# A change to a kernel

A Trainium2 kernel in raw Bass. Each change is traced through the code before it is run; then its result is given, and at the end why.

## The inputs

From the reference program:

~~~python
D_MODEL = 1024
BATCH = 1
SEQ = 1024
DEPTH = 2
CHUNK = 64
N_META = 16
Q_BLOCK = 128
A_HEADS = 4
A_DH = 64
A_DV = 2 * A_DH
A_QK = A_HEADS * 2 * A_DH
A_W = A_HEADS * A_DV
B_HEADS = 8
B_DH = 64
B_W = B_HEADS * B_DH
EVEN_W = A_W + B_W
EVEN_SPLITS = (A_QK, A_QK, A_W, A_W, B_W, B_W, B_W, B_W)
EVEN_IN = 2 * A_QK + 2 * A_W + 4 * B_W
C_HEADS = 8
C_NOPE = 128
C_ROPE = 64
C_DV = 128
C_QK = C_NOPE + C_ROPE
Q_LORA = 512
KV_LORA = 256
C_W = C_HEADS * C_DV
ODD_SPLITS = (Q_LORA, KV_LORA, C_ROPE, C_W)
ODD_IN = Q_LORA + KV_LORA + C_ROPE + C_W
ROPE_THETA = 10000.0
LN_EPS = 1e-5
RMS_EPS = 1e-6
ALPHA = (2.0 * DEPTH) ** 0.25
BETA = (8.0 * DEPTH) ** -0.25
N_EVEN = (DEPTH + 1) // 2
N_ODD = DEPTH // 2
kernel_name = "hybrid_diff_stickbreak_mla_streaming"
_drawn_inputs = setup_inputs
def setup_inputs(seed: int = 0) -> dict:
    key = jax.random.key(seed)
    k = jax.random.split(key, 18)
    n = jax.random.normal
    f32 = jnp.float32
    return {
        "x": n(k[0], (BATCH, SEQ, D_MODEL), f32),
        "meta": n(k[1], (N_META, D_MODEL), f32),
        "ln_g": 1.0 + 0.02 * n(k[2], (DEPTH, D_MODEL), f32),
        "ln_b": 0.02 * n(k[3], (DEPTH, D_MODEL), f32),
        "ev_w_in": n(k[4], (N_EVEN, D_MODEL, EVEN_IN), f32) * D_MODEL ** -0.5,
        "ev_w_out": n(k[5], (N_EVEN, EVEN_W, D_MODEL), f32) * (EVEN_W ** -0.5 * BETA),
        "ev_lam_q1": 0.1 * n(k[6], (N_EVEN, A_DH), f32),
        "ev_lam_k1": 0.1 * n(k[7], (N_EVEN, A_DH), f32),
        "ev_lam_q2": 0.1 * n(k[8], (N_EVEN, A_DH), f32),
        "ev_lam_k2": 0.1 * n(k[9], (N_EVEN, A_DH), f32),
        "ev_subln": 1.0 + 0.02 * n(k[10], (N_EVEN, A_DV), f32),
        "od_w_in": n(k[11], (N_ODD, D_MODEL, ODD_IN), f32) * D_MODEL ** -0.5,
        "od_q_norm": 1.0 + 0.02 * n(k[12], (N_ODD, Q_LORA), f32),
        "od_w_uq": n(k[13], (N_ODD, Q_LORA, C_HEADS * C_QK), f32) * Q_LORA ** -0.5,
        "od_kv_norm": 1.0 + 0.02 * n(k[14], (N_ODD, KV_LORA), f32),
        "od_w_ukv": n(k[15], (N_ODD, KV_LORA, C_HEADS * (C_NOPE + C_DV)), f32) * KV_LORA ** -0.5,
        "od_w_out": n(k[16], (N_ODD, C_W, D_MODEL), f32) * (C_W ** -0.5 * BETA),
    }
def setup_inputs(seed=0):
    import zlib
    import numpy as np
    out = dict(_drawn_inputs(seed))
    spreads = {}
    factors = {'meta': 4.227,
     'ev_lam_q1': 64.0,
     'ev_lam_k1': 6.28,
     'ev_lam_q2': 4.479,
     'ev_lam_k2': 8.0,
     'ev_subln': 8.0,
     'od_q_norm': 8.0,
     'od_w_uq': 2.98,
     'od_kv_norm': 8.0}
    for name, (base, spread) in spreads.items():
        noise = np.random.default_rng([zlib.crc32(name.encode()), seed]).standard_normal(out[name].shape)
        drawn = base * np.exp(spread * noise) if base else spread * noise
        out[name] = jnp.asarray(drawn.astype(out[name].dtype))
    for name, factor in factors.items():
        out[name] = (out[name] * factor).astype(out[name].dtype)
    return out
~~~

## The kernel

This version passes the check below. Parts that the changes do not touch are left out, as marked.

~~~python
import concourse.bass as bass
from concourse import mybir
from contextlib import ExitStack
import math
import numpy as np
F32 = mybir.dt.float32
F32R = mybir.dt.float32r
BF16 = mybir.dt.bfloat16
F16 = mybir.dt.float16
ALU = mybir.AluOpType
ACT = mybir.ActivationFunctionType
AX_X = mybir.AxisListType.X
META, SEQ, D = 16, 1024, 1024
TOK = META + SEQ
KD = D // 128
CHUNK = 64
CHUNKS = [(0, 352), (352, 344), (696, 344)]
X_PIECES = [(k0, c0, w) for c0, w in CHUNKS for k0 in (0, KD // 2)]
NB = SEQ // 128
A_UNITS, B_UNITS, HEADS = 4, 4, 8
UNITS = A_UNITS + B_UNITS
DH = 64
# ... lines 23 to 28 left out
QL_T, KVL_T = 4, 2
MASKED = -1.0e30
NRING = 3
SBANKS = 3
META_Q = NB
# ... lines 34 to 42 left out
def query_cols(i):
    return (0, META) if i == META_Q else (META + 128 * i, 128)
def turns_of(blocks):
    if blocks == [META_Q]:
        return [[0]]
    top = blocks[-1] + 1
    return [[0]] + [[a, a + 1] for a in range(1, top, 2)]
def maps_of(kind):
    return 2 if kind == "A" else 1
def merged(*streams):
    placed = []
    for n, (steps, begin, end) in enumerate(streams):
        for k, step in enumerate(steps):
            placed.append((begin + (end - begin) * (k + 0.5) / len(steps), n, k, step))
    return [p[3] for p in sorted(placed, key=lambda p: p[:3])]
def make_plan():
    plan = []
    groups = []
    tsteps = []
    def group_list(layer, u):
        x = [[2 * j, 2 * j + 1] for j in range(NB // 2)]
# ... lines 64 to 71 stand in the diff
        out, late = [], []
        for slot, i in enumerate(groups[gid][4]):
            t = len(tsteps)
            tsteps.append((gid, i, slot))
# ... lines 76 to 80 left out
    def value_steps(gid):
        n = len(turns_of(groups[gid][4]))
        out = [("T", gid, 0)]
        for k in range(1, n):
# ... lines 85 to 99 stand in the diff
                gid = len(groups)
                groups.append(g)
# ... lines 102 to 140 stand in the diff
    plan.extend(proj("cq", 0)[:2])
    plan.append(("OT", 0))
    plan.extend(proj("cq", 0)[2:])
    for j in range(1, QL_T):
# ... lines 145 to 153 left out
        plan.extend(proj("g1", h))
    for kind in ("kn", "vn", "qr", "qn"):
        plan.extend(proj(kind, 0))
    plan.append(("VT", 1, 0))
# ... lines 158 to 171 stand in the diff
         "kn": KVL_T, "vn": KVL_T, "qn": QL_T, "qr": QL_T}
PROJ = [s for s in PLAN if s[0] == "P"]
PTURN = {s: n for n, s in enumerate(PROJ)}
N_CONSTS = 7
TILES = []
for _s in PROJ:
    if _s[1] not in NORMS and _s[3] == 0:
# ... lines 179 to 186 stand in the diff
    for s in items:
        n += bool(good(s))
        out[s] = n
    return out
HI_COUNT = count_before(PROJ, lambda s: s[1] not in NO_HI)
S_CHUNK, _n = {}, 0
S_OWNER = []
# ... lines 194 to 197 left out
S_FREED = [S_OWNER[:n + 1].count(S_OWNER[n]) for n in range(len(S_OWNER))]
# ... lines 199 to 207 left out
T_TURN, RING, _t, _r = {}, {}, 0, 0
# ... lines 209 to 215 left out
        RING[_s[1], _s[2]] = _r
# ... lines 217 to 219 left out
            T_TURN[_s, _k] = _t
            _t += 1
B_GROUPS = [g for g in range(len(GROUPS)) if GROUPS[g][1] == "B"]
GROUP_STEPS = {g: [t for t in range(len(TSTEPS)) if TSTEPS[t][0] == g] for g in range(len(GROUPS))}
# ... lines 224 to 232 stand in the diff
    for at, s in enumerate(PLAN):
        if s[0] == "O":
            start = at + 1
# ... lines 236 to 247 left out
O_AT = {s: n for n, s in enumerate(O_STEPS)}
# ... lines 249 to 251 left out
def square_used(k):
    n_cq = QL_T * len(CHUNKS)
    kind, nt, c, j = ("ncq", QL_T, *divmod(k, QL_T)) if k < n_cq else ("nckv", KVL_T, *divmod(k - n_cq, KVL_T))
    if j == nt - 1:
        return "proj_done", PTURN[("P", kind, 0, c)] + 1
    before = c * (nt - 1) + (0 if kind == "ncq" else len(CHUNKS) * (QL_T - 1))
    return "lsq_used", before + j + 1
def unit_groups(layer, u):
    return [g for g in range(len(GROUPS)) if GROUPS[g][0] == layer and GROUPS[g][2] == u]
def q_scale(u):
    return SCALE64 / SLOPES[u] if u < A_UNITS else 1.0
def last_turn(kind, u):
    return PTURN[("P", kind, u, len(CHUNKS) - 1)]
def trunk_kernel(nc, ht, x, meta, w0, wo0, w1, wuq_n, wuq_r, wukv, wo1, lng, lnb, lam, subln,
                 qnorm, kvnorm, dist, masks, eyeb, rope, out):
    yd = nc.dram_tensor("y_scratch", (2, UNITS, 128, TOK), F32, kind="Internal").ap()
    gd = nc.dram_tensor("gate_scratch", (HEADS, 128, TOK), F32, kind="Internal").ap()
    hd = nc.dram_tensor("h1_scratch", (SEQ, D), F32, kind="Internal").ap()
    ctx = ExitStack()
    with ctx:
        def sem(name):
            return ctx.enter_context(nc.semaphore(name))
        def sb(name, shape, dt, where=ctx):
            return where.enter_context(nc.sbuf_tensor(name, shape, dt))
        big = sb("big", [128, 2, KD, TOK], F32R)
        wraw = sb("wraw", [128, 2, KD * 128], F32)
        wsp = sb("wsp", [128, 2, 2, KD, 128], F32R)
# ... lines 279 to 287 left out
        wok = big[:, :, :, 0:D]
        st = ExitStack()
# ... lines 290 to 292 left out
        gate = sb("gate", [128, TOK], F32, st)
        ot = sb("ot", [128, TOK], F32, st)
        sq = sb("sq", [128, TOK], F32, st)
        otmp = sb("otmp", [64, 256], F32, st)
        distt = sb("distt", [128, TOK], F16, st)
        st2 = ExitStack()
# ... lines 299 to 302 left out
        tb = sb("tb", [128, 2, 2, TOK], F32, st)
        pb = sb("pb", [128, 2, 2, TOK], F32, st)
        st.close()
# ... lines 306 to 313 stand in the diff
        st2.close()
        st2 = ExitStack()
        lraw = sb("lraw", [128, QL_T + KVL_T, TOK], F32, st2)
# ... lines 317 to 319 left out
        st = ExitStack()
# ... lines 321 to 325 left out
        gate1 = sb("gate1", [128, TOK], F32, st)
# ... lines 327 to 329 left out
        ropet = sb("ropet", [128, 2, TOK], F32, st)
        kpe = sb("kpe", [128, TOK], F32R, st)
        rtmp = sb("rtmp", [128, 2, 352], F32, st)
# ... lines 333 to 340 stand in the diff
        st.close()
        bank = [ctx.enter_context(nc.psum_tensor(f"bank{n}", [128, 512], F32)) for n in range(8)]
        PJ, SC, TR, PO = bank[0:2], bank[2:5], bank[5:7], bank[7]
        lat = {"ncq": (0, QL_T, 1), "nckv": (QL_T, KVL_T, 1 + QL_T)}
        L0T = dict(ring=ring, pb=pb, vtok=vtok, vt=vt, gate=gate, ot=ot)
        L1T = dict(ring=ring1, pb=pb1, vtok=vtok1, vt=vt1, gate=gate1, ot=ot1)
        def bufs(layer):
# ... lines 348 to 355 stand in the diff
        def slot(name, n):
            return S[f"{name}_{n % 2}"]
        def arrived(eng, name, n):
            eng.wait_ge(slot(name, n), 16 * (n // 2 + 1))
        def all_arrived(eng, name, count):
            for n in range(max(count - 2, 0), count):
                arrived(eng, name, n)
        block = ctx.enter_context(nc.Block())
        lo_hi = lambda ap: ap.bitcast(F32)
# ... lines 365 to 370 left out
        def w_src(kind, u):
# ... lines 372 to 383 left out
            if kind == "qr":
                return wuq_r[u // 2]
            return wukv[u, 0 if kind == "kn" else 1]
# ... lines 387 to 393 stand in the diff
                while issued[0] <= min(upto, len(WEIGHTS) - 1):
                    n = issued[0]
# ... lines 396 to 402 stand in the diff
                    sp.dma_start(dst, src).then_inc(slot("w_raw", n), 16)
                    issued[0] += 1
            issued = [0]
# ... lines 406 to 409 left out
            sp.dma_start(eyebf[:, :], eyeb).then_inc(S["consts"], 16)
            sp.dma_start(mask[:, :, :], masks).then_inc(S["consts"], 16)
            sp.dma_start(distt[:, :], dist).then_inc(S["consts"], 16)
            sp.dma_start(lamv[:, :, :], lam).then_inc(S["consts"], 16)
            sp.dma_start(rmsg[:, 0:1], subln).then_inc(S["consts"], 16)
            sp.dma_start(rmsg[:, 1:5], qnorm).then_inc(S["consts"], 16)
            sp.dma_start(rmsg[:, 5:7], kvnorm).then_inc(S["consts"], 16)
            weights(1)
            for s in PLAN:
                if s[0] == "P":
                    if s[1] not in NORMS and s[3] == 0:
                        weights(WEIGHT_AT[s[1:3]] + 2)
                    if s == ("P", "cq", 0, 0):
                        sp.wait_ge(S["tr_lo"], T_TURN[("O", 0, NB - 1), 1] + 1)
                        all_arrived(sp, "h_stored", NB)
                        sp.dma_start(ropet[:, :, :], rope).then_inc(S["rope_in"], 16)
# ... lines 426 to 448 stand in the diff
                if s[0] == "O":
# ... lines 450 to 463 stand in the diff
                    src = (hd[128 * b:128 * b + 128, :] if layer else
                           meta[:, :] if b == META_Q else x[128 * b:128 * b + 128, :])
                    sp.dma_start(xr[0:rows, n % 2, :], src).then_inc(slot("res_in", n), 16)
            all_arrived(sp, "h_stored", 2 * NB)
        @block.gpsimd
        def _(pool):
            step = [0]
            def tick(ins):
                step[0] += 1
                ins.then_inc(S["pool_step"], 1)
# ... lines 474 to 478 left out
            nc.gpsimd.affine_select(out=eye[:, :], in_=eye[:, :], compare_op=ALU.not_equal, fill=1.0,
                                    base=0, pattern=[[-1, 128]], channel_multiplier=1)\
                .then_inc(S["const_pool"], 1)
            def split(hi, lo, raw):
                pool.wait_ge(S["pool_step"], tick(nc.gpsimd.tensor_scalar(hi, raw, 1.0, 1.0, ALU.mult, ALU.mult)))
                return nc.gpsimd.tensor_tensor(lo, raw, lo_hi(hi), ALU.subtract)
            def split_weights(upto):
                while split_[0] <= min(upto, len(WEIGHTS) - 1):
                    n = split_[0]
                    kind, u = WEIGHTS[n]
                    arrived(pool, "w_raw", n)
                    if kind in ("wo0", "wo1"):
                        if u == 0:
# ... lines 492 to 500 stand in the diff
            split_ = [0]
            split_weights(0)
            for s in PLAN:
                if s[0] == "P" and s[1] not in NORMS and s[3] == 0:
# ... lines 505 to 514 stand in the diff
                    pool.wait_ge(S["ln_scaled"], n + 1)
                    nc.gpsimd.tensor_tensor(rs[0:rows, n % 2, :], rs[0:rows, n % 2, :], lg[0:rows, 1, :],
                                            ALU.add).then_inc(S["h_ready"], 1)
# ... lines 518 to 520 left out
        def turn_extent(g, k):
            blocks = GROUPS[g][4]
# ... lines 523 to 528 left out
        def v_parts(s, k, part):
            _, layer, u = s
# ... lines 531 to 539 left out
        def _(act):
            A = nc.scalar.activation
# ... lines 542 to 546 left out
            def evacuate(s):
                _, kind, u, c = s
                if kind in NO_HI:
                    return
                turn = PTURN[s]
                c0, w = CHUNKS[c]
                cc = slice(c0, c0 + w)
                src = PJ[turn % 2]
                if kind in ("ncq", "nckv"):
                    t0, nt, _ = lat[kind]
# ... lines 557 to 559 left out
                    for j in range(nt):
# ... lines 561 to 564 left out
                        A(lsq[:, k % 2, 0:w], lraw[:, t0 + j, cc], ACT.Square).then_inc(S["lat_sq"], 1)
                act.wait_ge(S["proj_done"], turn + 1)
# ... lines 567 to 569 left out
                elif kind == "q0":
                    for m in range(2):
                        for z in range(2):
                            ins = A(qst[64 * z:64 * z + 64, m, 0, cc], src[64 * m:64 * m + 64, 0:w],
# ... lines 574 to 580 stand in the diff
                        arrived(act, "g_stored", u - 2)
                    ins = A(gtmp[:, u % 2, cc], src[:, 0:w], ACT.Sigmoid)
                elif kind == "rms0":
# ... lines 584 to 586 left out
                elif kind in ("kpe", "qr"):
                    if turn >= 1:
                        act.wait_ge(S["proj_evac"], turn)
# ... lines 590 to 597 left out
            def turned_v(s):
                _, layer, u = s
# ... lines 600 to 607 left out
            def sigmoids(t, c):
                g, i, slot = TSTEPS[t]
# ... lines 610 to 641 left out
            def turned_weights(g, k):
# ... lines 643 to 645 left out
                if r >= NRING:
                    act.wait_ge(S["pv_done"], r - NRING + 1)
                act.wait_ge(S["tr_done"], t + 1)
                A(R[0:rows, r % NRING, 0, 0:w], TR[t % 2][0:rows, 0:w], ACT.Copy).then_inc(S["tr_hi"], 1)
            def output(g):
                _, kind, _, _, blocks = GROUPS[g]
                if kind != "B":
                    return
                w = META if blocks == [META_Q] else 256
# ... lines 655 to 675 stand in the diff
                act.wait_ge(S["ln_stats"], n + 1)
                A(small[0:rows, o + 14:o + 15], small[0:rows, o + 13:o + 14], ACT.Sqrt, bias=eps[0:rows, 1:2])\
                    .then_inc(S["ln_mid"], 1)
# ... lines 679 to 681 left out
            def store_block(s):
                _, layer, b = s
# ... lines 684 to 687 left out
                dst = out if layer else hd
                act.dma_start(dst[128 * b:128 * b + 128, :], (res1 if layer else res)[:, n % 2, :])\
                    .then_inc(slot("h_stored", NB * layer + b), 16)
            def turned_h(s):
                b = s[2]
                c0, w = query_cols(b)
# ... lines 694 to 717 left out
                    act.wait_ge(S["o_evac"], unit_groups(0, s[1])[-1] + 1)
# ... lines 719 to 734 left out
        def _(dve):
            V = nc.vector
            step = [0]
            def then(ins):
                step[0] += 1
                ins.then_inc(S["dve_step"], 1)
                dve.wait_ge(S["dve_step"], step[0])
# ... lines 742 to 765 left out
            def evacuate(s):
# ... lines 767 to 786 left out
                    ins = V.tensor_copy((vt1 if kind == "vn" else vt)[:, cc], src[:, 0:w])
# ... lines 788 to 816 left out
                elif kind == "qr":
# ... lines 818 to 822 left out
                    for h in range(2):
                        for z in range(2):
                            ins = V.tensor_tensor(qpe[64 * z:64 * z + 64, h, 1, cc], rtmp[64 * h:64 * h + 64, 1, 0:w],
                                                  lo_hi(qpe[64 * h:64 * h + 64, h, 0, cc]), ALU.subtract)
                elif kind == "kn":
                    ins = V.tensor_tensor(kh[:, u % 2, 1, cc], src[:, 0:w], lo_hi(kh[:, u % 2, 0, cc]), ALU.subtract)
                elif kind == "qn":
                    ins = V.tensor_tensor(qh[:, 1, cc], src[:, 0:w], lo_hi(qh[:, 0, cc]), ALU.subtract)
                ins.then_inc(S["proj_evac"], 1)
            def turned_v(s):
                for k in range(3):
                    dve.wait_ge(S["tr_hi"], T_TURN[s, k] + 1)
                    for dst, hi, src in v_parts(s, k, 1):
                        ins = V.tensor_tensor(dst, src, lo_hi(hi), ALU.subtract)
# ... lines 837 to 872 left out
                V.tensor_scalar(nm, mx, -(SLOPES[u] if kind == "A" else SCALE192), None, ALU.mult)\
                    .then_inc(S["max_ready"], 1)
            def weights(t):
                g, i, slot = TSTEPS[t]
                layer, kind, u, head, _ = GROUPS[g]
                n = keys_of(i)
                rows = META if i == META_Q else 128
                st_ = lambda a, b: stat[0:rows, t % 4, a:b]
                P = bufs(layer)["pb"][0:rows, g % 2, slot, :]
                chunks = score_chunks(i)
                if kind != "C":
                    p_free(dve, g)
                if kind == "A":
                    dve.wait_ge(S["exp_done"], MAPS_DONE[t, 1])
                    then(V.reciprocal(st_(12, 14), st_(8, 10)))
                    V.tensor_scalar(P[:, 0:n], tb[0:rows, t % 2, 0, 0:n], st_(12, 13), None, ALU.mult)
                    then(V.tensor_scalar(st_(14, 15), st_(13, 14), small[0:rows, 59:60], None, ALU.mult))
                    V.scalar_tensor_tensor(out=P[:, 0:n], in0=tb[0:rows, t % 2, 1, 0:n], scalar=st_(14, 15), in1=P[:, 0:n],
                                           op0=ALU.mult, op1=ALU.add).then_inc(S["p_ready"], 1)
                elif kind == "B":
                    dve.wait_ge(S["s_free_act"], S_FREED[S_CHUNK[t, 0, len(chunks) - 1]])
                    skip = tb[0:rows, t % 2, 0, :]
                    V.memset(P[:, n - 1:n], 1.0)
                    then(V.tensor_tensor_scan(P[:, 0:n - 1][:, ::-1], skip[:, 1:n][:, ::-1], skip[:, 1:n][:, ::-1], 1.0,
                                              ALU.mult, ALU.bypass))
                    V.tensor_tensor(P[:, 0:n], P[:, 0:n], tb[0:rows, t % 2, 1, 0:n], ALU.mult).then_inc(S["p_ready"], 1)
                else:
                    dve.wait_ge(S["s_free_act"], S_FREED[S_CHUNK[t, 0, len(chunks) - 1]])
                    if len(chunks) > 1:
                        then(V.reduce_sum(st_(12, 13), st_(8, 8 + len(chunks)), AX_X))
                        then(V.reciprocal(st_(13, 14), st_(12, 13)))
                    else:
                        then(V.reciprocal(st_(13, 14), st_(8, 9)))
                    V.tensor_scalar(P[:, 0:n], P[:, 0:n], st_(13, 14), None, ALU.mult).then_inc(S["p_ready"], 1)
            def turned_weights(g, k):
# ... lines 908 to 910 left out
                dve.wait_ge(S["tr_hi"], t + 1)
                V.tensor_tensor(R[0:rows, r % NRING, 1, 0:w], TR[t % 2][0:rows, 0:w],
                                lo_hi(R[0:rows, r % NRING, 0, 0:w]), ALU.subtract).then_inc(S["tr_lo"], 1)
# ... lines 914 to 954 stand in the diff
                base = (NB + 1) * layer
                arrived(dve, "res_in", n)
                dve.wait_ge(S["y_done"], n + 1)
                if n - base >= 2:
                    before = O_STEPS[n - 2]
                    if before[2] != META_Q:
                        arrived(dve, "h_stored", NB * layer + before[2])
                    if layer == 0:
                        dve.wait_ge(S["tr_done"], T_TURN[before, 1] + 1)
                for half in range(2):
                    hs = slice(512 * half, 512 * half + 512)
                    ins = V.scalar_tensor_tensor(out=rs[0:rows, n % 2, hs], in0=xr[0:rows, n % 2, hs], scalar=ALPHA,
                                                 in1=bank[2 * (n % 2) + half][0:rows, :], op0=ALU.mult, op1=ALU.add)
                ins.then_inc(S["y_evac"], 1)
                dve.wait_ge(S["y_evac"], n + 1)
                for half in range(2):
                    ins = V.bn_stats(small[0:rows, o + 6 * half:o + 6 * half + 6], rs[0:rows, n % 2, 512 * half:512 * half + 512])
                then(ins)
                V.bn_aggr(small[0:rows, o + 12:o + 14], small[0:rows, o:o + 12]).then_inc(S["ln_stats"], 1)
                dve.wait_ge(S["ln_mid"], n + 1)
                then(V.reciprocal(small[0:rows, o + 15:o + 16], small[0:rows, o + 14:o + 15]))
                V.scalar_tensor_tensor(out=small[0:rows, o + 16:o + 17], in0=small[0:rows, o + 12:o + 13], scalar=-1.0,
                                       in1=small[0:rows, o + 15:o + 16], op0=ALU.mult, op1=ALU.mult).then_inc(S["ln_rstd"], 1)
# ... lines 978 to 981 left out
            def turned_h(s):
                b = s[2]
                c0, w = query_cols(b)
# ... lines 985 to 1018 left out
                    last = None
        @block.tensor
        def _(pe):
# ... lines 1022 to 1028 stand in the diff
                if c == 0:
                    pe.wait_ge(S["w_ready"], WEIGHT_AT[kind, u] + 1)
                if kind == "cq" and u == 0:
                    pe.wait_ge(S["tr_lo"], T_TURN[("O", 0, (c0 + w - 1 - META) // 128), 1] + 1)
                if turn >= 2:
                    pe.wait_ge(S["proj_evac"], turn - 1)
                if (kind, u, c) in (("kn", 0, 0), ("qr", 0, 0)):
                    pe.wait_ge(S["proj_evac"], last_turn("nckv" if kind == "kn" else "ncq", 0) + 1)
                dst = PJ[turn % 2][:, 0:w]
                for k in range(kt):
                    if turn < len(CHUNKS) and k % (KD // 2) == 0:
# ... lines 1040 to 1046 stand in the diff
                        else:
                            yield
            def norm_sum(s):
                _, kind, u, c = s
                turn = PTURN[s]
                c0, w = CHUNKS[c]
                if turn >= 2:
                    pe.wait_ge(S["proj_evac"], turn - 1)
                dst = PJ[turn % 2][:, 0:w]
# ... lines 1056 to 1058 left out
                else:
                    _, nt, _ = lat[kind]
# ... lines 1061 to 1067 left out
            def turn_v(s):
                _, layer, u = s
# ... lines 1070 to 1109 left out
            def turn_weights(g, k):
# ... lines 1111 to 1118 left out
                for tile in turns_of(blocks)[k]:
                    for slot, i in enumerate(blocks):
# ... lines 1121 to 1123 left out
                        k0, wide = (0, META) if tile == 0 else (META + 128 * (tile - 1), 128)
# ... lines 1125 to 1128 left out
            def product(g, k):
                layer, kind, u, head, blocks = GROUPS[g]
                B = bufs(layer)
# ... lines 1132 to 1151 left out
                                 stop=(final and j == len(prods) - 1))
                    at += wide
                ins.then_inc(S["pv_done"], 1)
# ... lines 1155 to 1171 stand in the diff
                _, layer, b = s
                n = O_AT[s]
                rows = META if b == META_Q else 128
                pe.wait_ge(S["h_ready"], n + 1)
# ... lines 1176 to 1227 left out
    part = {"A": [0, 512, 1024, 1536], "B": [2048, 2560, 3072, 3584]}
# ... lines 1229 to 1244 left out
    wo0 = a["ev_w_out"][0].reshape(KD, 128, D).transpose(1, 0, 2)
    wo1 = a["od_w_out"][0].reshape(KD, 128, D).transpose(1, 0, 2)
# ... lines 1247 to 1272 left out
~~~

## The check

Each version is built for the chip and then run in the instruction-level simulator with its race detector on. The run must end, and the outputs must be finite and agree with the reference within bounds. A version can fail by a data race, a semaphore race, a deadlock, NaN or inf, wrong values, a read of memory that it has not written, or a refusal by the build. The simulator fills memory that was never written with NaN and refuses most reads of bytes that still belong to an earlier tile.

## Change 1, to the kernel above

~~~diff
--- before.py
+++ after.py
@@ -64,8 +64,8 @@
         if layer == 1:
             return [(1, "C", u, 0, b) for b in x]
         if u < A_UNITS:
-            return [(0, "A", u, 0, b) for b in x + [[META_Q]]]
-        return [(0, "B", u, m, b) for m in range(2) for b in x + [[META_Q]]]
+            return [(0, "A", u, 0, b) for b in [[META_Q]] + x]
+        return [(0, "B", u, m, b) for m in range(2) for b in [[META_Q]] + x]
     def proj(kind, u):
         return [("P", kind, u, c) for c in range(len(CHUNKS))]
     def score_steps(gid):
@@ -85,15 +85,12 @@
             out += [("T", gid, k), ("X", gid, k - 1)]
         return out + [("X", gid, n - 1), ("Y", gid)]
     def final_steps(layer, u):
-        out = []
-        if layer == 0 and u < A_UNITS:
-            out = [("SQ", u)] + proj("rms0", u)
-        return out + [("F", layer, u)]
+        return [("SQ", u)] + proj("rms0", u) + [("F", u)] if layer == 0 and u < A_UNITS else []
     def run_layer(layer, fills, q_next):
         before = None
         for u in range(UNITS):
             gl = group_list(layer, u)
-            first, early, fill = fills(u)
+            early, second, fill = fills(u)
             total = sum(keys_of(i) for g in gl for i in g[4])
             done = placed = 0
             for gi, g in enumerate(gl):
@@ -102,39 +99,37 @@
                 s_steps, s_late = score_steps(gid)
                 v_steps = value_steps(before) if before is not None else []
                 done += sum(keys_of(i) for i in g[4])
-                opening, closing = gi == 0, gi == len(gl) - 1
-                if opening:
-                    plan.extend(first)
-                    part = early
+                p = SPREAD[g[1]]
+                if gi == 0:
+                    keys_first = done
+                    plan.extend(merged((s_steps, p[0], 1.0), (v_steps, 0.0, p[1]), (early, 0.0, 1.0)))
+                    plan.extend(s_late)
+                    if u >= 1:
+                        plan.extend(final_steps(layer, u - 1))
+                    before = gid
+                    continue
+                upto = min(len(fill), math.ceil(len(fill) * (done - keys_first) / (total - keys_first) * p[6]))
+                part = fill[placed:upto]
+                placed = max(placed, upto)
+                if gi == 1:
+                    plan.extend(merged((s_steps, 0.0, 1.0), (second, 0.0, 0.8), (v_steps, 0.85, 1.0),
+                                       (part, 0.8, 1.0)))
+                    plan.extend(s_late)
+                elif gi == len(gl) - 1:
+                    plan.extend(merged((s_steps, 0.0, p[4]), (v_steps, p[2], 1.0), (part, 0.0, p[4]),
+                                       (q_next(u), p[4], 1.0), (s_late, p[5], 1.0)))
                 else:
-                    share = (done - keys_first) / (total - keys_first)
-                    upto = min(len(fill), math.ceil(len(fill) * share * FILL_HASTE))
-                    part = fill[placed:upto]
-                    placed = max(placed, upto)
-                if opening:
-                    keys_first = done
-                q_steps = q_next(u) if closing else []
-                if closing:
-                    plan.extend(merged((s_steps, 0.0, SPREAD[4]), (v_steps, SPREAD[2], 1.0), (part, 0.0, SPREAD[4]),
-                                       (q_steps, SPREAD[4], 1.0), (s_late, SPREAD[5], 1.0)))
-                elif opening:
-                    plan.extend(merged((s_steps, SPREAD[0], 1.0), (v_steps, 0.0, SPREAD[1]), (part, 0.0, 1.0)))
+                    plan.extend(merged((s_steps, 0.0, p[3]), (v_steps, p[2], 1.0), (part, 0.0, 1.0)))
                     plan.extend(s_late)
-                else:
-                    plan.extend(merged((s_steps, 0.0, SPREAD[3]), (v_steps, SPREAD[2], 1.0), (part, 0.0, 1.0)))
-                    plan.extend(s_late)
-                if opening and u >= 1:
-                    plan.extend(final_steps(layer, u - 1))
                 before = gid
-        plan.extend(value_steps(before))
-        plan.extend(final_steps(layer, UNITS - 1))
+        plan.extend([("YL", layer, 0), ("YL", layer, 1)] + value_steps(before))
     for kind in ("k0", "v0", "q0"):
         plan.extend(proj(kind, 0))
     plan.append(("VT", 0, 0))
     def fills0(u):
         if u + 1 == UNITS:
-            return [], [], proj("g0", u) + [("WO", 0)]
-        return [], proj("k0", u + 1), proj("g0", u) + proj("v0", u + 1) + [("VT", 0, u + 1)]
+            return [], proj("g0", u), [("WO", 0)]
+        return proj("k0", u + 1), proj("g0", u), proj("v0", u + 1) + [("VT", 0, u + 1)]
     run_layer(0, fills0, lambda u: proj("q0", u + 1) if u + 1 < UNITS else [])
     for b in [META_Q] + list(range(NB)):
         plan.append(("O", 0, b))
@@ -158,14 +153,15 @@
     def fills1(u):
         if u + 1 == HEADS:
             return [], [("L", u)], [("WO", 1)]
-        return [], [("L", u)] + proj("kn", u + 1), proj("vn", u + 1) + [("VT", 1, u + 1)]
+        return proj("kn", u + 1), [("L", u)], proj("vn", u + 1) + [("VT", 1, u + 1)]
     run_layer(1, fills1, lambda u: (proj("qr", u + 1) if (u + 1) % 2 == 0 else []) + proj("qn", u + 1)
               if u + 1 < HEADS else [])
     for b in range(NB):
         plan.append(("O", 1, b))
     return plan, groups, tsteps
-FILL_HASTE = 1.1
-SPREAD = [0.15, 0.95, 0.15, 0.9, 0.6, 0.85]
+SPREAD = {"A": [0.15, 0.95, 0.15, 0.9, 0.6, 0.85, 1.1],
+          "B": [0.15, 0.95, 0.15, 0.9, 0.6, 0.85, 1.1],
+          "C": [0.15, 0.95, 0.15, 0.9, 0.6, 0.85, 1.1]}
 PLAN, GROUPS, TSTEPS = make_plan()
 NORMS = ("rms0", "ncq", "nckv")
 KT_OF = {"q0": KD, "k0": KD, "v0": KD, "g0": KD, "cq": KD, "ckv": KD, "kpe": KD, "g1": KD,
@@ -179,8 +175,13 @@
         TILES.append(_s[1:3])
 TILE_AT = {s: n for n, s in enumerate(TILES)}
 _l0 = sum(1 for k, _ in TILES if k[1] == "0")
-WEIGHTS = TILES[:_l0] + [("wo0", k) for k in range(KD)] + TILES[_l0:] + [("wo1", k) for k in range(KD)]
+O_STEPS = [s for s in PLAN if s[0] == "O"]
+O_AT = {s: n for n, s in enumerate(O_STEPS)}
+WEIGHTS = TILES[:_l0] + [("wo0", k) for k in range(KD)] + [("y", n) for n in range(NB + 1)] \
+    + TILES[_l0:] + [("wo1", k) for k in range(KD)] + [("y", n) for n in range(NB + 1, 2 * NB + 1)]
 WEIGHT_AT = {s: n for n, s in enumerate(WEIGHTS)}
+STATIONARY = [s for s in WEIGHTS if s[0] not in ("wo0", "wo1")]
+SLOT = {s: n % 2 for n, s in enumerate(STATIONARY)}
 NO_HI = ("v0", "vn", "cq", "ckv")
 def count_before(items, good):
     out, n = {}, 0
@@ -224,9 +225,8 @@
 FIRST_C = min(t for t in range(len(TSTEPS)) if GROUPS[TSTEPS[t][0]][1] == "C")
 LAST_T = {g: T_TURN[g, len(turns_of(GROUPS[g][4])) - 1] for g in range(len(GROUPS))}
 V_TILES = [[0, 1, 2], [3, 4, 5], [6, 7, 8]]
-FINALS = [s for s in PLAN if s[0] == "F"]
-F_AT = {s: n for n, s in enumerate(FINALS)}
-O_STEPS = [s for s in PLAN if s[0] == "O"]
+STORES = [s for s in PLAN if s[0] == "F" or (s[0] == "Y" and GROUPS[s[1]][1] != "A")]
+STORE_AT = {s: n for n, s in enumerate(STORES)}
 def make_fill():
     fill = [None] * len(PLAN)
     start = 0
@@ -306,8 +306,6 @@
         st = ExitStack()
         h1t = sb("h1t", [128, 2, KD, TOK], F32R, st)
         st2 = ExitStack()
-        yraw = sb("yraw", [128, 2, KD, 128], F32, st2)
-        ysp = sb("ysp", [128, 2, 2, KD, 128], F32R, st2)
         xres = sb("xres", [128, 2, D], F32, st2)
         res = sb("res", [128, 2, D], F32, st2)
         lngb = sb("lngb", [128, 2, D], F32, st2)
@@ -333,8 +331,6 @@
         lsq = rtmp
         st.close()
         st = ExitStack()
-        yraw1 = sb("yraw1", [128, 2, KD, 128], F32, st)
-        ysp1 = sb("ysp1", [128, 2, 2, KD, 128], F32R, st)
         xres1 = sb("xres1", [128, 2, D], F32, st)
         res1 = sb("res1", [128, 2, D], F32, st)
         lngb1 = sb("lngb1", [128, 2, D], F32, st)
@@ -348,8 +344,8 @@
             return L1T if layer else L0T
         names = """consts const_dve const_pool x_in_0 x_in_1 x_in_2 x_in_3 x_in_4 x_in_5 x_split w_raw_0 w_raw_1 w_ready w_used proj_done proj_hi
             proj_evac s_done s_free_dve s_free_act max_ready exp_done p_ready tr_done tr_hi tr_lo
-            pv_done o_done o_tmp o_evac sq_done unit_done y_stored act_step dve_step pool_step
-            g_done g_stored_0 g_stored_1 g_loaded y_in_0 y_in_1 res_in_0 res_in_1 y_hi y_split y_done y_evac
+            pv_done o_done o_tmp o_evac sq_done unit_done y_stored_0 y_stored_1 act_step dve_step pool_step
+            g_done g_stored_0 g_stored_1 g_loaded res_in_0 res_in_1 y_done y_evac
             res_used ln_mid ln_mid2 ln_norm ln_scaled h_ready h_stored_0 h_stored_1 lnp_in lam_exp rope_in
             lat_sq lsq_used x_hi ln_stats ln_rstd""".split()
         S = {n: sem(n) for n in names}
@@ -387,7 +383,13 @@
         LAST0 = last_turn("g0", UNITS - 1)
         LAST_IN1 = last_turn("g1", HEADS - 1)
         LAST1 = last_turn("qn", HEADS - 1)
-        F_L0 = sum(1 for s in FINALS if s[1] == 0)
+        def store_of(layer, b):
+            blocks = [0, 1] if b == META_Q else [b // 2 * 2, b // 2 * 2 + 1]
+            g = [g for g in unit_groups(layer, UNITS - 1) if GROUPS[g][4] == blocks][-1]
+            return STORE_AT["Y", g]
+        def group_cols(g):
+            blocks = GROUPS[g][4]
+            return (0, META) if blocks == [META_Q] else (META + 128 * blocks[0], 256)
         @block.sync
         def _(sp):
             def weights(upto):
@@ -396,7 +398,14 @@
                     kind, u = WEIGHTS[n]
                     if n >= 2:
                         sp.wait_ge(S["w_ready"], n - 1)
-                    if kind in ("wo0", "wo1"):
+                    if kind == "y":
+                        _, layer, b = O_STEPS[u]
+                        c0, _ = query_cols(b)
+                        for k in (1, 0):
+                            arrived(sp, "y_stored", store_of(layer, b) - k)
+                        dst = wraw[:, n % 2, :].rearrange("p (k c) -> p k c", k=KD)
+                        src = yd[layer, :, :, c0:c0 + 128].rearrange("u p c -> p u c")
+                    elif kind in ("wo0", "wo1"):
                         dst, src = wraw[:, n % 2, :], (wo1 if kind == "wo1" else wo0)[:, u, :]
                     else:
                         dst, src = wraw[:, n % 2, 0:KT_OF[kind] * 128], w_src(kind, u)
@@ -426,23 +435,31 @@
                     if s[1] == "g1" and s[3] == len(CHUNKS) - 1:
                         sp.wait_ge(S["proj_evac"], PTURN[s] + 1)
                         sp.dma_start(gd[s[2]], gtmp[:, s[2] % 2, :]).then_inc(slot("g_stored", s[2]), 16)
-                if s[0] == "F":
-                    n = F_AT[s]
-                    sp.wait_ge(S["unit_done"], n + 1)
-                    a = META if s[1] else 0
-                    sp.dma_start(yd[s[1], s[2], :, a:TOK], bufs(s[1])["ot"][:, a:TOK]).then_inc(S["y_stored"], 16)
+                if s in STORE_AT:
+                    if s[0] == "F":
+                        u = s[1]
+                        sp.wait_ge(S["unit_done"], u + 1)
+                        dst, src = yd[0, u], ot[:, :]
+                    else:
+                        layer, kind, u, head, _ = GROUPS[s[1]]
+                        c0, w = group_cols(s[1])
+                        rows = slice(DH * head, DH * head + DH) if kind == "B" else slice(0, 128)
+                        sp.wait_ge(S["o_evac"], s[1] + 1)
+                        dst, src = yd[layer, u, rows, c0:c0 + w], bufs(layer)["ot"][rows, c0:c0 + w]
+                    sp.dma_start(dst, src).then_inc(slot("y_stored", STORE_AT[s]), 16)
                 if s[0] == "L":
                     if s[1] == 0:
                         all_arrived(sp, "g_stored", HEADS)
                     else:
-                        sp.wait_ge(S["unit_done"], F_L0 + s[1])
+                        sp.wait_ge(S["o_evac"], unit_groups(1, s[1] - 1)[-1] + 1)
                     sp.dma_start(gate1[:, :], gd[s[1]]).then_inc(S["g_loaded"], 16)
+                if s[0] == "YL":
+                    weights(WEIGHT_AT["y", (NB + 1) * s[1] + s[2]])
                 if s[0] == "WO":
                     weights(WEIGHT_AT[("wo1" if s[1] else "wo0"), KD - 1])
                 if s[0] == "O" and O_AT[s] in (0, NB + 1):
                     layer = s[1]
-                    fins = len(FINALS) if layer else F_L0
-                    sp.wait_ge(S["y_stored"], 16 * fins)
+                    all_arrived(sp, "y_stored", STORE_AT["Y", unit_groups(layer, UNITS - 1)[-1]] + 1)
                     g_, b_ = (lngb1 if layer else lngb)[:, 0, :], (lngb1 if layer else lngb)[:, 1, :]
                     sp.dma_start(g_, lng[layer:layer + 1, :].to_broadcast([128, D])).then_inc(S["lnp_in"], 16)
                     sp.dma_start(b_, lnb[layer:layer + 1, :].to_broadcast([128, D])).then_inc(S["lnp_in"], 16)
@@ -450,14 +467,9 @@
                     layer, b = s[1], s[2]
                     n = O_AT[s]
                     rows = META if b == META_Q else 128
-                    c0, _ = query_cols(b)
-                    base = (NB + 1) * layer
-                    yr, xr = (yraw1, xres1) if layer else (yraw, xres)
-                    if n - base >= 2:
-                        sp.wait_ge(S["y_split"], n - 1)
-                    sp.dma_start(yr[:, n % 2, :, :],
-                                 yd[layer, :, :, c0:c0 + 128].rearrange("u p c -> p u c")).then_inc(slot("y_in", n), 16)
-                    if n - base >= 2:
+                    xr = xres1 if layer else xres
+                    weights(WEIGHT_AT["y", n] + 1)
+                    if n - (NB + 1) * layer >= 2:
                         sp.wait_ge(S["y_evac"], n - 1)
                     if layer:
                         all_arrived(sp, "h_stored", NB)
@@ -492,9 +504,13 @@
                             pool.wait_ge(S["proj_done"], (LAST1 if kind == "wo1" else LAST0) + 1)
                         split(wok[:, 0, u, :], wok[:, 1, u, :], wraw[:, n % 2, :]).then_inc(S["w_ready"], 1)
                     else:
-                        kt, i = KT_OF[kind], TILE_AT[kind, u]
+                        kt, i = KT_OF.get(kind, KD), STATIONARY.index((kind, u))
                         if i >= 2:
-                            pool.wait_ge(S["proj_done"], last_turn(*TILES[i - 2]) + 1)
+                            before = STATIONARY[i - 2]
+                            if before[0] == "y":
+                                pool.wait_ge(S["y_done"], before[1] + 1)
+                            else:
+                                pool.wait_ge(S["proj_done"], last_turn(*before) + 1)
                         split(wsp[:, i % 2, 0, 0:kt, :], wsp[:, i % 2, 1, 0:kt, :],
                               wraw[:, n % 2, 0:kt * 128].rearrange("p (k c) -> p k c", k=kt)).then_inc(S["w_ready"], 1)
                     split_[0] += 1
@@ -505,10 +521,12 @@
                     split_weights(WEIGHT_AT[s[1:3]] + 1)
                 if s[0] == "WO":
                     split_weights(WEIGHT_AT[("wo1" if s[1] else "wo0"), KD - 1])
+                if s[0] == "YL":
+                    split_weights(WEIGHT_AT["y", (NB + 1) * s[1] + s[2]])
                 if s[0] == "O":
                     layer, b = s[1], s[2]
                     n = O_AT[s]
-                    base = (NB + 1) * layer
+                    split_weights(WEIGHT_AT["y", n] + 1)
                     rs = res1 if layer else res
                     lg = lngb1 if layer else lngb
                     rows = META if b == META_Q else 128
@@ -574,7 +592,10 @@
                                     ACT.Copy, scale=q_scale(u))
                 elif kind == "g0":
                     if c == 0 and u >= 1:
-                        act.wait_ge(S["unit_done"], u)
+                        if u - 1 < A_UNITS:
+                            act.wait_ge(S["unit_done"], u)
+                        else:
+                            act.wait_ge(S["o_evac"], unit_groups(0, u - 1)[-1] + 1)
                     ins = A(gate[:, cc], src[:, 0:w], ACT.Sigmoid)
                 elif kind == "g1":
                     if c == 0 and u >= 2:
@@ -655,21 +676,9 @@
                 act.wait_ge(S["pv_done"], RING[g, len(turns_of(blocks)) - 1] + 1)
                 act.wait_ge(S["o_evac"], g)
                 A(otmp[:, 0:w], PO[64:128, 0:w], ACT.Copy).then_inc(S["o_tmp"], 1)
-            def y_split(n):
-                layer = O_STEPS[n][1]
-                base = (NB + 1) * layer
-                arrived(act, "y_in", n)
-                if n - base >= 2:
-                    act.wait_ge(S["y_done"], n - 1)
-                A((ysp1 if layer else ysp)[:, n % 2, 0, :, :], (yraw1 if layer else yraw)[:, n % 2, :, :], ACT.Copy)\
-                    .then_inc(S["y_hi"], 1)
             def norm_block(s):
                 _, layer, b = s
                 n = O_AT[s]
-                if n in (0, NB + 1):
-                    y_split(n)
-                if n not in (NB, 2 * NB):
-                    y_split(n + 1)
                 rows = META if b == META_Q else 128
                 o = 32 * (n % 2)
                 rs = res1 if layer else res
@@ -914,41 +923,35 @@
             def output(g):
                 layer, kind, u, head, blocks = GROUPS[g]
                 B = bufs(layer)
-                c0, w = (0, META) if blocks == [META_Q] else (META + 128 * blocks[0], 256)
-                done = F_AT[("F", layer, u)]
-                if g == unit_groups(layer, u)[0] and done > 0:
-                    dve.wait_ge(S["y_stored"], 16 * done)
+                c0, w = group_cols(g)
+                O = B["ot"]
+                if kind == "A":
+                    if u >= 1 and g == unit_groups(0, u)[0]:
+                        arrived(dve, "y_stored", STORE_AT["F", u - 1])
+                    dve.wait_ge(S["pv_done"], RING[g, len(turns_of(blocks)) - 1] + 1)
+                    V.tensor_copy(O[:, c0:c0 + w], PO[:, 0:w]).then_inc(S["o_evac"], 1)
+                    return
+                n = STORE_AT["Y", g]
+                arrived(dve, "y_stored", n - 2)
                 if kind == "B":
+                    if g == unit_groups(0, A_UNITS)[0]:
+                        arrived(dve, "y_stored", STORE_AT["F", A_UNITS - 1])
+                    rows = slice(DH * head, DH * head + DH)
                     dve.wait_ge(S["o_tmp"], B_GROUPS.index(g) + 1)
-                    V.tensor_tensor(B["ot"][64 * head:64 * head + 64, c0:c0 + w], PO[0:64, 0:w], otmp[:, 0:w], ALU.add)\
+                    then(V.tensor_tensor(O[rows, c0:c0 + w], PO[0:64, 0:w], otmp[:, 0:w], ALU.add))
+                    V.tensor_tensor(O[rows, c0:c0 + w], O[rows, c0:c0 + w], gate[rows, c0:c0 + w], ALU.mult)\
                         .then_inc(S["o_evac"], 1)
                 else:
+                    dve.wait_ge(S["g_loaded"], 16 * (u + 1))
                     dve.wait_ge(S["pv_done"], RING[g, len(turns_of(blocks)) - 1] + 1)
-                    V.tensor_copy(B["ot"][:, c0:c0 + w], PO[:, 0:w]).then_inc(S["o_evac"], 1)
+                    V.tensor_tensor(O[:, c0:c0 + w], PO[:, 0:w], gate1[:, c0:c0 + w], ALU.mult).then_inc(S["o_evac"], 1)
             def gated(s):
-                _, layer, u = s
-                B = bufs(layer)
-                a = META if layer else 0
-                if layer:
-                    dve.wait_ge(S["g_loaded"], 16 * (u + 1))
-                elif u < A_UNITS:
-                    dve.wait_ge(S["proj_evac"], last_turn("rms0", u) + 1)
-                dve.wait_ge(S["o_evac"], unit_groups(layer, u)[-1] + 1)
-                V.tensor_tensor(B["ot"][:, a:TOK], B["ot"][:, a:TOK], B["gate"][:, a:TOK], ALU.mult)\
-                    .then_inc(S["unit_done"], 1)
-            def y_split(n):
-                layer = O_STEPS[n][1]
-                yr, ys = (yraw1, ysp1) if layer else (yraw, ysp)
-                dve.wait_ge(S["y_hi"], n + 1)
-                V.tensor_tensor(ys[:, n % 2, 1, :, :], yr[:, n % 2, :, :], lo_hi(ys[:, n % 2, 0, :, :]), ALU.subtract)\
-                    .then_inc(S["y_split"], 1)
+                u = s[1]
+                dve.wait_ge(S["proj_evac"], last_turn("rms0", u) + 1)
+                V.tensor_tensor(ot[:, :], ot[:, :], gate[:, :], ALU.mult).then_inc(S["unit_done"], 1)
             def norm_block(s):
                 _, layer, b = s
                 n = O_AT[s]
-                if n in (0, NB + 1):
-                    y_split(n)
-                if n not in (NB, 2 * NB):
-                    y_split(n + 1)
                 rows = META if b == META_Q else 128
                 o = 32 * (n % 2)
                 rs, xr, lg = (res1, xres1, lngb1) if layer else (res, xres, lngb)
@@ -1022,7 +1025,7 @@
             mm = nc.tensor.matmul
             def project(s):
                 _, kind, u, c = s
-                n, turn = TILE_AT[kind, u], PTURN[s]
+                turn = PTURN[s]
                 kt = KT_OF[kind]
                 c0, w = CHUNKS[c]
                 rhs, k0 = rhs_of(kind)
@@ -1040,7 +1043,7 @@
                         pe.wait_ge(S["x_split"], 2 * turn + k // (KD // 2) + 1)
                     for a, b in ((0, 0), (0, 1), (1, 0)):
                         last = k == kt - 1 and a == 1
-                        ins = mm(dst, wsp[:, n % 2, a, k, :], rhs[:, b, k0 + k, c0:c0 + w],
+                        ins = mm(dst, wsp[:, SLOT[kind, u], a, k, :], rhs[:, b, k0 + k, c0:c0 + w],
                                  start=(k == 0 and a == 0 and b == 0), stop=last)
                         if last:
                             ins.then_inc(S["proj_done"], 1)
@@ -1155,17 +1158,22 @@
             def out_block(s):
                 _, layer, b = s
                 n = O_AT[s]
-                ys = ysp1 if layer else ysp
-                pe.wait_ge(S["y_split"], n + 1)
+                pe.wait_ge(S["w_ready"], WEIGHT_AT["y", n] + 1)
                 if n in (0, NB + 1):
                     pe.wait_ge(S["w_ready"], WEIGHT_AT[("wo1" if layer else "wo0"), KD - 1] + 1)
-                if n >= 2:
+                if n - (NB + 1) * layer >= 2:
                     pe.wait_ge(S["y_evac"], n - 1)
+                elif n == (NB + 1) * layer:
+                    pe.wait_ge(S["proj_evac"], (LAST1 if layer else LAST0) + 1)
+                else:
+                    for b_ in (-1, -2, -3):
+                        x_ = len(S_OWNER) + b_ if layer else S_CHUNK[FIRST_C, 0, 0] + b_
+                        pe.wait_ge(S["s_free_" + S_OWNER[x_]], S_FREED[x_])
                 for half in range(2):
                     dst = bank[2 * (n % 2) + half]
                     for k in range(KD):
                         for a, c in ((0, 0), (0, 1), (1, 0)):
-                            ins = mm(dst[:, :], ys[:, n % 2, a, k, :], wok[:, c, k, 512 * half:512 * half + 512],
+                            ins = mm(dst[:, :], wsp[:, SLOT["y", n], a, k, :], wok[:, c, k, 512 * half:512 * half + 512],
                                      start=(k == 0 and a == 0 and c == 0), stop=(k == KD - 1 and a == 1))
                 ins.then_inc(S["y_done"], 1)
             def turn_h(s):
~~~

### Trace

1. The hunks, in order.
 - Plan: META group moves first in A and B; `final_steps` shrinks to A; fill becomes `early, second, fill`; `YL` steps added; `SPREAD` per kind.
 - `WEIGHTS` gains `("y", n)`; `STATIONARY` and `SLOT` index `wsp`.
 - `STORES`/`STORE_AT` replace `FINALS`/`F_AT`.
 - SBUF: `yraw`, `ysp`, `yraw1`, `ysp1` go, so later allocations in those stacks move down.
 - Semaphores: `y_stored_0/1` replace `y_stored`; `y_in`, `y_hi`, `y_split` go.
 - SP: y blocks load through `wraw`; stores per group.
 - Pool: y blocks split into `wsp`.
 - ACT: `g0` wait; `y_split` removed.
 - DVE: gate multiply inside `output` for B and C; `gated` only for A; `y_split` removed.
 - PE: `SLOT` in `project`; new waits in `out_block`.

2. Plan, A unit: groups META, [0,1], [2,3], [4,5], [6,7]. At gi 0 the previous unit's value steps and k0 of u+1 are placed, then SQ, rms0, F of u-1. At gi 1 the g0 chunks lie below 0.67 (three steps over 0 to 0.8), the META value steps start past 0.85 and fill past 0.8. At closing, q0 lies above 0.6 and scores below. No two weight tiles interleave, so the two-slot rotation of `wsp` holds.

3. Can two stores on one `y_stored` slot be in flight at once? Stores 0 to 3 are F of units 0 to 3; each A unit's first output waits `STORE_AT["F", u - 1]`, so they are serial. Store 4 (unit 4, META, head 0) waits stores 2 and 3. Later outputs wait `arrived(dve, "y_stored", n - 2)` before `o_evac`, and SP waits `o_evac` before issuing n. One transfer per slot at a time, as the Trainium skill's DMA page demands of a shared completion semaphore.

4. Does a y load see its data? For META, `store_of` picks blocks [0,1], head 1; k = 1 and 0 wait that store and META of head 1, covering every earlier store by parity. Columns 0:128 are covered by those two. For layer 1, b = 7 waits the last two stores. Closed.

5. Does B's multiply read a finished gate? Its `o_tmp` comes from an ACT copy behind the g0 sigmoid in plan order, and ACT is FIFO by the Trainium skill's PSUM text; DVE's own g0 multiply into `gate` is covered by the `then` on the add. The overwrite of `gate` waits `o_evac` of unit u-1. C waits `g_loaded` at 16*(u+1), and the next L waits the preceding unit's `o_evac`. The add into `ot` is fenced by `then`; rows 64:128 match between `ot` and `gate`.

6. `gated` loses its `o_evac` wait. rms0 depends on SQ, and ACT's SQ carries `act.wait_ge(S["o_evac"], unit_groups(0, s[1])[-1] + 1)`; the rms0 `proj_evac` therefore follows it.

7. `wsp` rotation: y0 and y1 follow the last two layer-0 tiles and wait their `proj_done`; y2 waits `y_done` 1; cq 0 after y8 waits `y_done` 8 for y7. SP's `wraw` slots wait `w_ready` n-1. SP's YL waits only on stores placed earlier. No cycle appears.

8. `out_block`, layer 1: n = 9 uses banks 2 and 3 but waits `proj_evac`, which concerns banks 0 and 1. Is SC unguarded? PE ran the last group's transposes first, which need `p_ready`; DVE's C branch of `weights` waits `s_free_act` of the last chunk before it. SC is free. n = 10 uses banks 0 and 1, covered by n = 9's earlier wait on the same queue. Closed.

9. SBUF, layer-1 tail: xres1, res1, lngb1 now occupy the start of `st`. They are written after `all_arrived(sp, "y_stored", ...)`, which follows every o_evac and every ot1 store. Closed.

10. SBUF, middle: `st2` above h1t held yraw 8192 bytes, ysp 16384, then xres, res, lngb of 8192 each. Formerly xres began at 24576 and res at 32768. Then `st2.close()` and `lraw` at the same base: 6 * 1040 * 4 = 24960 bytes. Formerly lraw covered yraw, ysp and 384 bytes of xres, which DVE itself reads. Now xres is 0 to 8192, res 8192 to 16384, lngb 16384 to 24576, so lraw covers all of res.

11. Who still reads res when lraw is written? ACT issues `act.dma_start(dst[128 * b...], res[:, n % 2, :])`, incrementing `h_stored`. Block 6 (n = 7) uses slot 1, bytes 12288 to 16384; block 7 (n = 8) uses slot 0, bytes 8192 to 12288. DVE's `norm_block` waits `h_stored` only for n-2: at n = 8 that is block 5. Blocks 6 and 7 are not covered there.

12. When is lraw written? Taking tile j as row j: cq 0 covers bytes 0 to 4160 (xres only). cq 1 covers 4160 to 8320, its last 32 columns inside res slot 0. cq 2 covers 8320 to 12480, res slot 0 and 192 bytes of slot 1. PE's wait for cq 0 is `tr_lo`, which proves the transposes of res finished but not the DMA read of it.

13. Does another chain carry `h_stored`? SP waits `all_arrived(sp, "h_stored", NB)` at ("P","cq",0,0), but `weights(WEIGHT_AT[s[1:3]] + 2)` stands before it, so cq 1 and cq 2 weights are issued ahead of the wait. cq 3's load comes after it, so cq 3 is ordered. `rope_in` can only reach the kpe work and what comes after it. The chain therefore misses cq 1 and cq 2.

14. The DVE lines that evacuate cq are left out; a wait on `h_stored` could stand there, but the earlier layout gave lraw no overlap with res and so no cause for one. The printed lines leave the DMA read of res and the DVE write of lraw unordered. Values in `hd` could also be spoilt, but the race would be reported first.

15. Forecast: the store scheme, bank reuse and weight rotation hold. The weak place is the moved res under lraw: the stores of blocks 6 and 7 against the cq 1 and cq 2 evacuations. A data race is the likeliest first failure, with doubt only from the hidden evacuation lines.

Verdict before the run: it fails with a data race (chance of passing: 36 in 100).

### Result

The version failed with a data race.

~~~text
PsumBankConflict: PSUM bank conflict (core 0): PE WRITE(bank0) and the earlier DVE READ(bank0) both use PSUM bank 0, partitions 0-31, and nothing orders them: the earlier instruction is DVE instruction #1341 and engine PE is only synchronized with DVE instructions through #1340.
Prior Instruction I-6203 : DVE TensorScalarPtr wait:S[tr_done]>=218 out=[dt.float32@res_set:[[2048, 128], [1, 512]]] in=[dt.float32@xres_set:[[2048, 128], [1, 512]], 1.4142135623730951, dt.float32@bank0_set:[[512, 128], [1, 512]]] op0=AluOpType.mult reverse0=False op1=AluOpType.add reverse1=False apply_transpose=False is_tensor_scalar_addr=False is_scalar_tensor_tensor=True is_tensor_tensor_scan=False negate_second_output=False 
Current Instruction I-13813 :  PE Matmult wait:S[proj_evac]>=107 out=[dt.float32@bank0_set:[[512, 128], [1, 352]]] in=[dt.float32r@h1t_set:[[16640, 128], [1, 352]], dt.float32r@wsp_set+2048:[[4096, 128], [1, 128]]] start_tensor_calc=True stop_tensor_calc=False tile_size=(128, 128) tile_position=(0, 0) 
~~~

## Trying a fix

The message sets PE's first write of bank 0 for ("P", "cq", 0, 0), turn 108 (`proj_evac` >= 107, 352 columns), against DVE #1341, the half-0 read of bank 0 in `norm_block`; the even block left unordered is n = 8. Before the change, Pool split cq 0 only after its `ln_scaled` wait for n = 8, so `w_ready` proved that read. Now `split_weights(WEIGHT_AT["y", n] + 1)` splits cq 0 ahead of that wait. The `proj_evac` wait counts no `norm_block`. A repair can give PE `y_evac` 9; the wait in `project` keeps the early split and also covers bank 1. Steps 10 to 13 name a possible second hole, if the left-out evacuation lines hold no wait on `h_stored`: `res` under `lraw`. A wait on `h_stored` before cq 1 closes it through `proj_done`.

~~~diff
--- before.py
+++ after.py
@@ -1034,4 +1034,8 @@
                 if kind == "cq" and u == 0:
                     pe.wait_ge(S["tr_lo"], T_TURN[("O", 0, (c0 + w - 1 - META) // 128), 1] + 1)
+                    if c == 0:
+                        pe.wait_ge(S["y_evac"], NB + 1)
+                if (kind, u, c) == ("cq", 1, 0):
+                    all_arrived(pe, "h_stored", NB)
                 if turn >= 2:
                     pe.wait_ge(S["proj_evac"], turn - 1)
~~~

`y_evac` 9 follows both half reads of n = 8, so banks 0 and 1 are free. The old `w_ready` chain already required the same event, so no cycle should come from it. The `h_stored` wait stands after the `OT` step and cq 0, whose last chunk already needs block 7 transposed; it deadlocks only if hidden ACT code issues the store later. Layer 1 has not been reached and may hide another fault, but its printed waits look complete. Chance of passing: 74 in 100.

The patched version passed the check.

The run confirms that `y_evac` 9 ends the conflict; the patched version was not run on a chip. That wait cures it: cq 0 may not write bank 0 during `norm_block` 8's read of it, and that overlap is what the wait takes away. The `h_stored` hunk was not tested alone. "A wait on `h_stored` before cq 1 closes it" rests on left-out evacuation lines; no run showed that race. That hunk holds PE itself; DVE's cq evacuation would be the narrower place.

## Why change 1 failed

The rule is the one the message applies, and the Trainium skill's PSUM page agrees: two engines on one bank and quadrant at the same time raise an error and spoil data. Before the change only the place of Pool's split, behind `pool.wait_ge(S["ln_scaled"], n + 1)`, kept PE out; its own `tr_lo` wait reaches block 2, and out_block n = 8 waits `y_evac` 7. A chip is exposed too (not run).

The trace in hindsight. The forecast of a data race was right, but by a wrong cause: `lraw` over `res`, never the bank. Step 15's "bank reuse … hold" is false: n = 8 and turn 108 share bank 0 unordered. Step 12's "proves the transposes of res finished" holds only for cq 0's last chunk; the wait of chunk 0, the one in the message, reaches block 2 only. Step 7 saw cq 0's split wait `y_done` 8, yet missed that it now precedes the wait for `ln_scaled` 9. The byte counts 24960, 8320 and 12480 recount correctly. Step 13's reading of SP's wait holds by the printed lines; step 14 rested on left-out evacuation lines. The failing run stopped at cq 0, and the patched version adds an `h_stored` wait ahead of cq 1, so neither run shows whether that overlap was a fault.

To carry over. When a change issues a step earlier in an engine's order, list what the old position implied: here a Pool split placed after a wait was the only printed ordering between a DVE read and the next PE write of the same PSUM bank.
